# A change to a kernel

A Trainium2 kernel in Tile. Each change is traced through the code before it is run; then its result is given, and at the end why.

## The inputs

From the reference program:

~~~python
D_MODEL = 1024
BATCH = 1
SEQ = 256
DEPTH = 1
F32 = jnp.float32
MEM_LEN = 256
DIFF_HEADS = 8
DIFF_HEAD_DIM = 64
DIFF_V_DIM = 2 * DIFF_HEAD_DIM
ROPE_THETA = 500000.0
ROT_DIM = DIFF_HEAD_DIM // 4
Q_BLOCK = 128
GDN_HEADS = 8
GDN_HEAD_DIM = 128
CONV_WIDTH = 4
CHUNK = 64
MEM_HEADS = 4
MEM_HEAD_DIM = D_MODEL // MEM_HEADS
N_EXPERTS = 32
TOP_K = 4
EXPERT_FF = D_MODEL
SWIGLU_LIMIT = 7.0
SWIGLU_ALPHA = 1.702
EXPERT_BLOCK = 128
DEEPNORM_ALPHA = (2 * DEPTH) ** 0.25
DEEPNORM_BETA = (8 * DEPTH) ** -0.25
DIFF_QK_W = DIFF_HEADS * 2 * DIFF_HEAD_DIM
DIFF_V_W = DIFF_HEADS * DIFF_V_DIM
GDN_W = GDN_HEADS * GDN_HEAD_DIM
IN_SPLITS = (DIFF_QK_W, DIFF_QK_W, DIFF_V_W, GDN_W, GDN_W, GDN_W, GDN_W,
             GDN_HEADS, GDN_HEADS, D_MODEL, D_MODEL)
IN_PROJ_W = 3 * DIFF_QK_W + 4 * GDN_W + 2 * GDN_HEADS + 2 * D_MODEL
kernel_name = "hybrid_diffattn_gdn_moe_deepnorm"
~~~

The reference program's inputs, by name, type and shape:

~~~text
x: float32 [1, 256, 1024]
mem: float32 [1, 256, 1024]
positions: int32 [1, 256]
w_in: float32 [1, 1024, 9232]
diff_lambda_q1: float32 [1, 64]
diff_lambda_k1: float32 [1, 64]
diff_lambda_q2: float32 [1, 64]
diff_lambda_k2: float32 [1, 64]
diff_subln_g: float32 [1, 128]
w_diff_o: float32 [1, 1024, 1024]
gdn_conv_w: float32 [1, 4, 3072]
gdn_A_log: float32 [1, 8]
gdn_dt_bias: float32 [1, 8]
gdn_norm_g: float32 [1, 128]
w_gdn_o: float32 [1, 1024, 1024]
w_mix_o: float32 [1, 1024, 1024]
ln1_g: float32 [1, 1024]
ln1_b: float32 [1, 1024]
w_cq: float32 [1, 1024, 1024]
w_ck: float32 [1, 1024, 1024]
w_cv: float32 [1, 1024, 1024]
w_co: float32 [1, 1024, 1024]
ln2_g: float32 [1, 1024]
ln2_b: float32 [1, 1024]
w_router: float32 [1, 1024, 32]
b_router: float32 [1, 32]
w_exp_in: float32 [1, 32, 1024, 2048]
b_exp_in: float32 [1, 32, 2048]
w_exp_out: float32 [1, 32, 1024, 1024]
b_exp_out: float32 [1, 32, 1024]
ln3_g: float32 [1, 1024]
ln3_b: float32 [1, 1024]
~~~

## The kernel

This version passes the check below. Parts that the changes do not touch are left out, as marked.

~~~python
import math
from contextlib import ExitStack
import numpy as np
import concourse.bacc as bacc
import concourse.bass as bass
import concourse.tile as tile
from concourse import mybir
from concourse.bass_utils import run_bass_kernel_spmd
from concourse.masks import make_identity
from concourse._compat import with_exitstack
F32 = mybir.dt.float32
F32R = mybir.dt.float32r
BF16 = mybir.dt.bfloat16
I32 = mybir.dt.int32
U32 = mybir.dt.uint32
AF = mybir.ActivationFunctionType
OP = mybir.AluOpType
AX = mybir.AxisListType
P = 128
D = 1024
T = 256
NT = T // P
KT = D // P
E = 32
CAP = 64
HD = 8
NB = (2, 3, 3)
NRING = (3, 3, 3)
NG = 2
ND = 4
DP = 8
ALPHA = 2.0 ** 0.25
LAMBDA_INIT = 0.8 - 0.6 * math.exp(0.0)
NEG = -1.0e30
BIG = 3.0e38
ROPE_THETA = 500000.0
ROT = 16
DQ, DK, DV, GQ, GK, GV, GZ, GB, GA, GTA, GTB = (
    0, 1024, 2048, 3072, 4096, 5120, 6144, 7168, 7176, 7184, 8208)
@with_exitstack
def layer_kernel(ctx, tc, a, out, dbg=None):
    nc = tc.nc
    dbg = dbg or {}
    def probe(name, src):
        if name in dbg:
            nc.sync.dma_start(dbg[name], src)
    PSUM = bass.MemoryType.PSUM
    left, right = ExitStack(), ExitStack()
    def pool(stack, name, bufs=1, side="left"):
        return stack.enter_context(tc.tile_pool(name=name, bufs=bufs, side=side, reuse_waits="tile"))
    stP = ExitStack()
    pg = stP.enter_context(tc.tile_pool(name="pg", bufs=NB[0], space=PSUM))
    pj = stP.enter_context(tc.tile_pool(name="pj", bufs=NB[1], space=PSUM))
    pp = stP.enter_context(tc.tile_pool(name="pp", bufs=NB[2], space=PSUM))
    keep = pool(ctx, "keep")
    ring = pool(ctx, "ring", bufs=NRING[0])
    def gbank(name):
        return pg.tile([P, 512], F32, tag="pg", name=name)
    def jbank(name):
        return pj.tile([P, 512], F32, tag="pj", name=name)
    def bank(name):
        return pp.tile([P, 512], F32, tag="pp", name=name)
    def v4(ps):
        return ps.rearrange("p (u c) -> p u c", u=4)
    def v2(ps, n=2):
        return ps.rearrange("p (u c) -> p u c", u=2)
# ... lines 67 to 75 left out
    def wchunk(view, name, parts=1):
        w = ring.tile([P, 8, 512], F32, tag="ring", name=name)
        n = 512 // parts
        for c in range(0, 512, n):
            nc.sync.dma_start(w[:, :, c:c + n], view[:, :, c:c + n])
        return w
    def sq(name, half):
        return a[name][0].rearrange("(k p) n -> p k n", p=P)[:, :, half * 512:half * 512 + 512]
    def split_load(dst, src, name):
        h, l = dst
        raw = ring.tile([P, KT, T], F32, tag="ring", name=name + "raw")
        for q in range(2):
            ks = slice(4 * q, 4 * q + 4)
            nc.sync.dma_start(raw[:, ks], src[:, ks])
            if q == 0 and name == "xT":
                nc.sync.dma_start(feat, a["feat"])
        for q in range(2):
            ks = slice(4 * q, 4 * q + 4)
# ... lines 94 to 96 left out
    def hl_tile(p, tag, name):
        t = p.tile([P, 2, 8, T], F32R, tag=tag, name=name)
        return t[:, 0], t[:, 1]
    feat = wk.tile([P, 8 * 16 + 96 + 2], F32, name="feat")
# ... lines 101 to 103 left out
    rows = tp.tile([P, 16 + 256], F32, tag="u", name="rows")
    alog, dtb = rows[:, 0:8], rows[:, 8:16]
    lamv = rows[:, 16:272].rearrange("p (i d) -> p i d", i=4)
    posi = wk.tile([P, NT], I32, name="posi")
    xT = hl_tile(A0, "xT", "xT")
    xraw = split_load(xT, a["xT"], "xT")
    ws0 = [wchunk(w_in[0], "w_g00", 2)]
    nc.sync.dma_start(rows, a["rows"].to_broadcast([P, 16 + 256]))
    nc.sync.dma_start(posi, a["positions"].rearrange("o (t p) -> p (o t)", p=P))
    upper = wk.tile([P, P], F32, name="upper")
    nc.sync.dma_start(upper, a["masks"][:, 0:P])
    msk = mk.tile([P, 3 * P + 7 * 32], F32, name="msk")
    nc.sync.dma_start(msk, a["masks"][:, P:])
    ident = keep.tile([P, P], F32, name="ident")
    make_identity(nc, ident)
    iota_s = keep.tile([P, T], F32, name="iota_s")
    nc.gpsimd.iota(iota_s, pattern=[[1, T]], base=0, channel_multiplier=0,
                   allow_small_or_imprecise_dtypes=True)
    Gt = keep.tile([P, NT, E], F32, name="Gt")
    posm = keep.tile([P, NT, E], F32, name="posm")
    cnt_i = keep.tile([1, E], I32, name="cnt_i")
    ones = wk.tile([P, P], F32, name="ones")
    nc.gpsimd.memset(ones, 1.0)
    def rsqrt(p, v, n, tag, steps=3):
        h = p.tile([P, n], I32, tag=tag + "h", name=tag + "h")
        nc.vector.tensor_scalar(h, v.bitcast(I32), 1, None, op0=OP.arith_shift_right)
        s = p.tile([P, n], I32, tag=tag + "s", name=tag + "s")
        nc.vector.tensor_scalar(s, h, -1.0, float(0x5F3759DF), op0=OP.mult, op1=OP.add)
        y = s.bitcast(F32)
        t = p.tile([P, n], F32, tag=tag + "t", name=tag + "t")
        r = p.tile([P, n], F32, tag=tag + "r", name=tag + "r")
# ... lines 135 to 143 left out
    abT = tp.tile([16, T], F32, tag="th", name="abT")
# ... lines 145 to 148 left out
    ab = wk.tile([P, NT, 16], F32, name="ab")
    nc.vector.tensor_copy(ab, ps_ab2[:, 0:32].rearrange("p (t n) -> p t n", t=NT))
    nc.vector.tensor_scalar(convw, convw, 0.5, None, op0=OP.mult)
    def split(raw, shape, name):
        h = hl.tile(shape, F32R, tag="wh", name=name + "h")
        l = hl.tile(shape, F32R, tag="wl", name=name + "l")
        nc.scalar.activation(h, raw, AF.Copy)
        nc.vector.tensor_tensor(l, raw, h, op=OP.subtract)
        return h, l
    def proj_fm(ps, src, w, cb, name):
        h, l = split(w[:, :, cb * P:(cb + 1) * P], [P, KT, P], f"{name}{cb}")
        for k in range(KT):
            nc.tensor.matmul(ps, h[:, k, :], src[0][:, k, :], start=k == 0, stop=False)
            nc.tensor.matmul(ps, h[:, k, :], src[1][:, k, :], start=False, stop=False)
            nc.tensor.matmul(ps, l[:, k, :], src[0][:, k, :], start=False, stop=k == KT - 1)
# ... lines 164 to 177 left out
    def fm_chunk(src, view, name, half, done):
        w = wchunk(view, f"w_{name}{half}")
        def part(pr):
            ps = jbank(f"ps_{name}{half}{pr}")
            for j in range(2):
                proj_fm(ps[:, j * T:(j + 1) * T], src, w, pr * 2 + j, f"w{name}{half}")
            j0 = half * 4 + pr * 2
            done(slice(j0, j0 + 2), v2(ps))
        return [lambda: part(0), lambda: part(1)]
    def fm_pairs(src, view, name, done):
        for half in range(2):
            for part in fm_chunk(src, view(half), name, half, done):
                part()
    def gate_chunk(c):
        i, half = c // 2, c % 2
        return fm_chunk(xT, w_in[14 + c], f"gt{i}", half, lambda js, ps: nc.scalar.activation(
            gates[i][:, js, :], ps, AF.Tanh, scale=0.5))
    goT = hl_tile(A0, "goT", "goT")
    gates = [A0.tile([P, 8, T], F32, tag=f"gate{i}", name=f"gate{i}") for i in range(2)]
# ... lines 197 to 199 left out
    def split_evac(dst, hs, ts, ps, scale, name):
        h, l = dst[0][:, hs, ts], dst[1][:, hs, ts]
        nc.scalar.activation(h, ps, AF.Copy, scale=scale)
        nc.vector.scalar_tensor_tensor(l, ps, scale, h, op0=OP.mult, op1=OP.subtract)
    B32 = [slice(32 * b, 32 * b + 32) for b in range(4)]
    def cmask(i):
        return msk[:, None, 3 * P + 32 * i:3 * P + 32 * i + 32].to_broadcast([P, 4, 32])
    def c4(ps):
        return ps[:, 0:128].rearrange("p (u c) -> p u c", u=4)
    def turn(dst, src):
        nc.vector.transpose(dst.rearrange("p u c -> p (u c)"), src.rearrange("p u c -> p (u c)"))
    def diag(ps, l, r):
        for u in range(4):
            for b in range(4):
                nc.tensor.matmul(ps[B32[b], u * 32:u * 32 + 32], l[B32[b], u, :], r[B32[b], u, :],
                                 start=True, stop=True, tile_position=(32 * b, 32 * b))
    units = [(hl_, c) for hl_ in range(2) for c in range(2)]
    marks = []
    def gdn_proj(g, extra=()):
        res = []
        ws = [ws0.pop() if ws0 else wchunk(w_in[2 * g], f"w_g{g}0"), wchunk(w_in[2 * g + 1], f"w_g{g}1")]
        for i in range(3):
            dst = gp.tile([P, 2, T], F32, tag="qkv"[i] + "T", bufs=2, name=f"{'qkv'[i]}T{g}")
            u = tp.tile([P, 2, T], F32, tag="u", name=f"u{g}{i}")
# ... lines 224 to 235 left out
            th = tp.tile([P, 2, T], F32, tag="th", name=f"th{g}{i}")
# ... lines 237 to 241 left out
        zs = gp.tile([P, NT, 2 * P], F32, tag="zs", bufs=2, name=f"zs{g}")
# ... lines 243 to 248 left out
    def gdn_chain(g, QT, KTt, VT, zs):
        H = [2 * g, 2 * g + 1]
        Hs = slice(2 * g, 2 * g + 2)
        ps_n = gbank(f"ps_n{g}")
        for i, src in enumerate((QT, KTt)):
            s2 = tp.tile([P, 2, T], F32, tag="th", name=f"s2_{i}{g}")
# ... lines 255 to 260 left out
        ss = gp.tile([P, 2, NT, 2], F32, tag="ss", name=f"ss{g}")
# ... lines 262 to 265 left out
        bk = gp.tile([P, NT, 2], F32, tag="bk", name=f"bk{g}")
        nc.vector.tensor_tensor(bk, beta[:, :, Hs], rk, op=OP.mult)
        bk2 = gp.tile([P, NT, 2], F32, tag="bk2", name=f"bk2{g}")
        nc.vector.tensor_tensor(bk2, bk, rk, op=OP.mult)
        nbkg = gp.tile([P, 2], F32, tag="nbkg", name=f"nbkg{g}")
        nc.vector.scalar_tensor_tensor(nbkg, bk2[:, 1, :], -1.0, eG[:, 1, Hs], op0=OP.mult, op1=OP.mult)
        psT = gbank(f"psT{g}")
        for u, (hh, c) in enumerate(units):
            gcol = gdec[:, c, H[hh]:H[hh] + 1]
            sl = psT[:, u * P:(u + 1) * P]
            nc.tensor.matmul(sl, gcol.to_broadcast([P, P]), upper, start=True, stop=False)
            nc.tensor.matmul(sl, identb, m_decT, start=False, stop=True)
        qkT = gp.tile([P, 4, P], F32, tag="qkT", name=f"qkT{g}")
# ... lines 279 to 282 left out
        for u, (hh, c) in enumerate(units):
            gcol = gdec[:, c, H[hh]:H[hh] + 1]
            sl = psD[:, u * P:(u + 1) * P]
            nc.tensor.matmul(sl, gcol.to_broadcast([P, P]), upper, start=True, stop=False)
            nc.tensor.matmul(sl, identb, m_dec, start=False, stop=True)
        L = gp.tile([P, 4, P], F32, tag="L", name=f"L{g}")
# ... lines 289 to 298 left out
        Lc, Rc, Tc = (gp.tile([P, 4, 32], F32, tag=n, name=f"{n}{g}") for n in ("Lc", "Rc", "Tc"))
        for b in range(4):
            if b % 2:
                nc.vector.tensor_copy(Lc[B32[b]], L[B32[b], :, B32[b]])
            else:
                nc.scalar.activation(Lc[B32[b]], L[B32[b], :, B32[b]], AF.Copy)
        turn(Rc, Lc)
# ... lines 306 to 309 left out
        R = gp.tile([P, 4, P], F32, tag="R", name=f"R{g}")
# ... lines 311 to 314 left out
        kx = gp.tile([P, 4, P], F32, tag="kx", name=f"kx{g}")
        for u, (hh, c) in enumerate(units):
            s = eGl[:, 0, H[hh]:H[hh] + 1] if c == 0 else nbkg[:, hh:hh + 1]
            nc.scalar.activation(kx[:, u, :], ps_k[:, u * P:(u + 1) * P], AF.Copy, scale=s)
        ps_v = gbank(f"ps_v{g}")
        for u, (hh, c) in enumerate(units):
            nc.tensor.transpose(ps_v[:, u * P:(u + 1) * P], VT[:, hh, c * P:(c + 1) * P], ident)
        vb = gp.tile([P, 4, P], F32, tag="vb", name=f"vb{g}")
# ... lines 323 to 330 left out
        for n in range(4):
            p1 = gbank(f"p1_{g}_{n}")
            diag(p1, Lc, Rc)
            W = gp.tile([P, 4, 32], F32, tag="W", name=f"W{g}_{n}")
# ... lines 335 to 346 left out
        W = gp.tile([P, 4, 32], F32, tag="W", name=f"W{g}_4")
# ... lines 348 to 361 left out
        T6 = gp.tile([P, 4, 64], F32, tag="T6", name=f"T6{g}")[0:64]
# ... lines 363 to 365 left out
        W6 = gp.tile([P, 4, 64], F32, tag="W6", name=f"W6{g}")[0:64]
# ... lines 367 to 371 left out
        go = gp.tile([P, NT, 2, P], F32, tag="go", name=f"go{g}")
# ... lines 373 to 378 left out
        vw = gp.tile([P, 4, P], F32, tag="vw", name=f"vw{g}")
# ... lines 380 to 386 left out
        S = gp.tile([P, 2, P], F32, tag="T6", name=f"S{g}")
# ... lines 388 to 397 left out
        v1 = gp.tile([P, 2, P], F32, tag="W6", name=f"v1{g}")
# ... lines 399 to 407 left out
        gss = gp.tile([P, NT, 2], F32, tag="gss", name=f"gss{g}")
        for c in range(NT):
            for hh in range(2):
                j = tp.tile([P, P], F32, tag="same", bufs=1, name=f"gj{g}{c}{hh}")
                nc.scalar.activation(j, go[:, c, hh, :], AF.Square, accum_out=gss[:, c, hh:hh + 1])
        rq2 = gp.tile([P, NT, 2], F32, tag="rq2", name=f"rq2{g}")
# ... lines 414 to 417 left out
        gsc = gp.tile([P, NT, 2], F32, tag="gsc", name=f"gsc{g}")
# ... lines 419 to 428 left out
    def diff_v(g2):
        w = wchunk(w_in[12 + g2], f"w_dv{g2}")
        dv = dp.tile([P, NT, 512], F32, tag="dv", bufs=1, name=f"dv{g2}")
        pss = proj_tm(xT, w, 0, 512, f"dv{g2}")
        for t in range(NT):
            nc.scalar.activation(dv[:, t], pss[t], AF.Copy)
        return dv
    def diff_qk(g):
        w = wchunk(w_in[8 + g], f"w_d{g}")
        dT = dp.tile([P, 4, T], F32, tag="dT", bufs=1, name=f"dT{g}")
        pss = proj_tm(xT, w, 0, 512, f"d{g}")
        for t in range(NT):
            nm = f"d{g}{t}"
            tok = dp.tile([P, 512], F32, tag="tok", name="tok" + nm)
            nc.scalar.activation(tok, pss[t], AF.Copy)
            v = tok.rearrange("p (g d) -> p g d", d=64)
            t1, t2 = v[:, :, 0:8], v[:, :, 8:16]
            cb = cos[:, t, None, :].to_broadcast([P, 8, 8])
            sb = sin[:, t, None, :].to_broadcast([P, 8, 8])
            r4 = dp.tile([P, 4, 8, 8], F32, tag="r4", bufs=1, name="r4" + nm)
            nc.vector.tensor_tensor(r4[:, 0], t1, cb, op=OP.mult)
# ... lines 450 to 461 left out
    def diff_attn(g, dT, dv):
        do = dp.tile([P, NT, 2, P], F32, tag="do", bufs=1, name=f"do{g}")
        dss = dp.tile([P, NT, 2], F32, tag="dss", bufs=1, name=f"dss{g}")
        for hh in range(2):
            h = 2 * g + hh
            ex = dp.tile([P, 2, 2, T], F32, tag="ex", name=f"ex{h}")
            mx = dp.tile([P, 2, 2], F32, tag="mx", name=f"mx{h}")
            se = dp.tile([P, 2, 2], F32, tag="se", name=f"se{h}")
            for c in range(2):
                ps = bank(f"ps_s{h}{c}")
                rows = slice(c * 64, c * 64 + 64)
                q, k = dT[rows, hh], dT[rows, 2 + hh]
                nc.tensor.matmul(ps[:, 0:P], q[:, 0:P], k[:, 0:P], start=True, stop=False)
                nc.tensor.matmul(ps[:, 0:P], identb, m_causal, start=False, stop=True)
# ... lines 476 to 494 left out
            pT = dp.tile([P, 3, P], F32, tag="pT", name=f"pT{h}")
# ... lines 496 to 501 left out
            for t in range(NT):
                j = tp.tile([P, P], F32, tag="same", bufs=1, name=f"dj{h}{t}")
# ... lines 504 to 514 left out
    with tc.issue_after(marks[1].ins), tc.issue_after(marks[0].ins):
        beta = wk.tile([P, NT, HD], F32, name="beta")
        gdec = wk.tile([P, NT, HD], F32, name="gdec")
# ... lines 518 to 520 left out
        spx = wk.tile([P, NT, HD], F32, name="spx")
        spa = wk.tile([P, NT, HD], F32, name="spa")
        spu = wk.tile([P, NT, HD], F32, name="spu")
        nc.vector.tensor_tensor(spx, ab[:, :, 8:16], dtb[:, None, :].to_broadcast([P, NT, HD]), op=OP.add)
        nc.vector.tensor_scalar(spa, spx, -1.0, None, op0=OP.mult)
        nc.vector.tensor_tensor(spa, spa, spx, op=OP.min)
# ... lines 527 to 534 left out
        nc.vector.scalar_tensor_tensor(gdec, spx, 0.0, gdec, op0=OP.max, op1=OP.add)
        nc.vector.scalar_tensor_tensor(gdec, gdec, -1.0, alog[:, None, :].to_broadcast([P, NT, HD]),
                                       op0=OP.mult, op1=OP.mult)
        ps_c = gbank("ps_c")
# ... lines 539 to 541 left out
        Gc = wk.tile([P, NT, HD], F32, name="Gc")
        Gn = wk.tile([P, NT, HD], F32, name="Gn")
        eG = wk.tile([P, NT, HD], F32, name="eG")
        eGl = wk.tile([P, NT, HD], F32, name="eGl")
# ... lines 546 to 551 left out
        identb = wk.tile([P, P], BF16, name="identb")
        nc.scalar.activation(identb, ident, AF.Copy)
        addm = wk.tile([P, 3, P], BF16, name="addm")
# ... lines 555 to 557 left out
        lprod = tp.tile([P, 2, 64], F32, tag="th", name="lprod")
        nc.vector.tensor_tensor(lprod[:, 0, :], lamv[:, 0, :], lamv[:, 1, :], op=OP.mult)
        nc.vector.tensor_tensor(lprod[:, 1, :], lamv[:, 2, :], lamv[:, 3, :], op=OP.mult)
        lsum = wk.tile([P, 2], F32, name="lsum")
        nc.vector.tensor_reduce(lsum, lprod, axis=AX.X, op=OP.add)
        nc.scalar.activation(lsum, lsum, AF.Exp)
        nlam = wk.tile([P, 1], F32, name="nlam")
# ... lines 565 to 567 left out
        posf = wk.tile([P, NT], F32, name="posf")
        nc.vector.tensor_copy(posf, posi)
        invf = np.power(np.float32(ROPE_THETA), -np.arange(0, ROT, 2, dtype=np.float32) / np.float32(ROT))
        ang = wk.tile([P, NT, 8], F32, name="ang")
        for i in range(8):
            nc.vector.tensor_scalar(ang[:, :, i], posf, float(invf[i]), None, op0=OP.mult)
        rr = wk.tile([P, NT, 8], F32, name="rr")
        rn = wk.tile([P, NT, 8], F32, name="rn")
        MAGIC = 12582912.0
        TWO_PI = 2.0 * math.pi
# ... lines 578 to 588 left out
        PI_LO = 3.1415925
        nc.vector.tensor_scalar(rr, rr, PI_LO, -PI_LO, op0=OP.min, op1=OP.max)
        nc.vector.tensor_scalar(rn, rn, PI_LO, -PI_LO, op0=OP.min, op1=OP.max)
        sin = wk.tile([P, NT, 8], F32, name="sin")
        cos = wk.tile([P, NT, 8], F32, name="cos")
# ... lines 594 to 596 left out
    for g in range(4):
# ... lines 598 to 602 left out
        if g < 3:
            cur = gdn_proj(g + 1, gate_chunk(g) if g < NG else ())
    for c in range(NG, 4):
        for part in gate_chunk(c):
# ... lines 607 to 614 left out
    def load_ln(name, p, tag):
        gb = p.tile([P, 2, D], F32, tag=tag, bufs=1, name=name + "_gb")
        nc.gpsimd.dma_start(gb[:, 0], a[name + "_g"].to_broadcast([P, D]))
        nc.gpsimd.dma_start(gb[:, 1], a[name + "_b"].to_broadcast([P, D]))
        return gb
    memT = hl_tile(mp_, "memT", "memT")
    xt = mp_.tile([P, NT, D], F32, tag="xt", name="xt")
    nc.gpsimd.dma_start(xt, a["x"][0].rearrange("(t p) d -> p t d", p=P))
    wr = mp_.tile([P, KT, E], F32, name="wr")
    br = mp_.tile([P, E], F32, name="br")
    wrs = mp_.tile([P, 2, E], F32, name="wrs")
    wrb = mp_.tile([P, KT, E], F32, name="wrb")
    lsum = mp_.tile([P, E], F32, name="lsum_r")
    lshift = mp_.tile([P, E], F32, name="lshift")
    lgx = mp_.tile([P, NT, E + 4], F32, name="lgx")
    m8 = mp_.tile([P, NT, 8], F32, name="m8")
    Mk = mp_.tile([P, NT, E], F32, name="Mk")
    rest = mp_.tile([P, NT, E + 4], F32, name="rest")
    nm = mp_.tile([P, NT], F32, name="nm")
    s4 = mp_.tile([P, NT], F32, name="s4")
    mT = hl_tile(mq_, "mT", "mT")
    mkT = mq_.tile([P, 8, T], F32, name="mkT")
    ln1 = load_ln("ln1", mq_, "ln")
    def merge_a(js, ps):
        nc.vector.scalar_tensor_tensor(gates[0][:, js, :], gates[0][:, js, :], 1.0, ps, op0=OP.add, op1=OP.mult)
    def merge_b(js, ps):
        g0, g1 = gates[0][:, js, :], gates[1][:, js, :]
        nc.vector.scalar_tensor_tensor(g1, g1, 1.0, ps, op0=OP.add, op1=OP.mult)
        nc.vector.tensor_tensor(g0, g0, g1, op=OP.add)
        split_evac(mT, js, slice(0, T), g0, 0.5, "mT")
# ... lines 645 to 648 left out
    ring2 = pool(ctx, "ring2", bufs=NRING[1])
    x2 = late.tile([P, NT, D], F32, name="x2")
    acc = late.tile([P, NT, D], F32, name="acc")
    ln2T = late.tile([P, KT, 2], F32, name="ln2T")
    nc.gpsimd.dma_start(ln2T, a["ln2_T"])
    def moments(p, halves, tag):
        mv = p.tile([P, NT, 2], F32, tag="ln_mv", name=tag + "_mv")
        for t in range(NT):
            nc.vector.bn_aggr(mv[:, t], halves[:, t].rearrange("p a b -> p (a b)"))
        ve = p.tile([P, NT], F32, tag="ln_ve", name=tag + "_ve")
        nc.vector.tensor_scalar(ve, mv[:, :, 1], 1e-5, None, op0=OP.add)
        rs = rsqrt(p, ve, NT, "ln")
        nb = p.tile([P, NT], F32, tag="ln_nb", name=tag + "_nb")
        nc.vector.scalar_tensor_tensor(nb, mv[:, :, 0], -1.0, rs, op0=OP.mult, op1=OP.mult)
        return rs, nb
    def residual(src, wname, res, dst, done=None):
        st = wk.tile([P, NT, 2, 6], F32, tag="ln_st", name=wname + "st")
# ... lines 666 to 677 left out
    def turned(src, half, done):
        for t in range(NT):
            ps = bank(f"ps_turn{t}")
            for u in range(4):
                k = half * 4 + u
                nc.tensor.transpose(ps[:, u * P:(u + 1) * P], src[:, t, k * P:(k + 1) * P], ident)
            done(slice(half * 4, half * 4 + 4), slice(t * P, (t + 1) * P), v4(ps))
# ... lines 685 to 695 left out
    mv_ = mq_.tile([P, NT, D], F32, tag="ln", name="mv_")
# ... lines 697 to 704 left out
    b1 = late.tile([3 * E, 2 * D], BF16, name="b1")
    sel3 = late.tile([3 * E, E], BF16, name="sel3")
    braw = ring2.tile([3 * E, 2 * D], F32, tag="ring2", name="braw")
    for i in range(3):
        rows = slice(i * E, (i + 1) * E)
        nc.gpsimd.dma_start(braw[rows, :], a["b_exp_in"][0])
        nc.scalar.activation(sel3[rows, :], ident[rows, rows], AF.Copy)
    nc.scalar.activation(b1, braw, AF.Copy)
    for i in (1, 2):
        for j in range(i, 3):
            rows = slice(j * E, (j + 1) * E)
            nc.vector.tensor_tensor(braw[rows, :], braw[rows, :], b1[rows, :], op=OP.subtract)
            nc.scalar.activation(b1[rows, :], braw[rows, :], AF.Copy)
    nc.gpsimd.dma_start(wr, a["w_router"][0].rearrange("(k p) e -> p k e", p=P))
    nc.gpsimd.dma_start(br, a["b_router"].to_broadcast([P, E]))
    nc.vector.tensor_tensor(wrb, wr, ln2T[:, :, 1:2].to_broadcast([P, KT, E]), op=OP.mult)
    nc.vector.tensor_tensor(wr, wr, ln2T[:, :, 0:1].to_broadcast([P, KT, E]), op=OP.mult)
    nc.vector.tensor_reduce(wrs[:, 0], wr.rearrange("p k e -> p e k"), axis=AX.X, op=OP.add)
    nc.vector.tensor_reduce(wrs[:, 1], wrb.rearrange("p k e -> p e k"), axis=AX.X, op=OP.add)
# ... lines 724 to 728 left out
    cqT = mp_.tile([P, 8, T], F32, tag="xt", name="cqT")
    coT = hl_tile(mp_, "memT", "coT")
    def cross(h):
# ... lines 732 to 736 left out
        mx = tp.tile([P, 2], F32, tag="cmx", name=f"cmx{h}")
        se = tp.tile([P, 2], F32, tag="cse", name=f"cse{h}")
        ex = tp.tile([P, 2, T], F32, tag="u", name=f"cex{h}")
# ... lines 740 to 751 left out
        pT = tp.tile([P, 2, T], F32, tag="th", name=f"cpT{h}")
# ... lines 753 to 766 left out
    x2T = mp_.tile([P, 8, T], F32, tag="xt", name="x2T")
    ps_lg = [gbank(f"ps_lg{t}") for t in range(NT)]
    def router(half):
        turned(x2, half, lambda ks, ts, ps: nc.scalar.activation(x2T[:, ks, ts], ps, AF.Copy))
        for t in range(NT):
            for k in range(half * 4, half * 4 + 4):
                nc.tensor.matmul(ps_lg[t][:, 0:E], x2T[:, k, t * P:(t + 1) * P], wr[:, k, :], start=k == 0,
                                 stop=k == KT - 1)
# ... lines 775 to 803 left out
    nc.vector.reciprocal(s4, s4)
    nc.vector.tensor_tensor(Gt, Gt, s4[:, :, None].to_broadcast([P, NT, E]), op=OP.mult)
    nc.vector.tensor_copy(cnt_i, ps[0:1, 128:128 + E])
    probe("Gt", Gt)
# ... lines 808 to 811 left out
    pg = ctx.enter_context(tc.tile_pool(name="pg2", bufs=2, space=PSUM))
    pp = ctx.enter_context(tc.tile_pool(name="pp2", bufs=4, space=PSUM))
    px = ctx.enter_context(tc.tile_pool(name="px2", bufs=2, space=PSUM))
    stE = ExitStack()
    md = pool(stE, "md", bufs=2, side="right")
    ring3 = pool(ctx, "ring3")
    RINGS = [(ring2, "ring2")] * 3 + [(ring, "ring"), (ring3, "r0"), (ring3, "r1"), (ring, "ring"), (ring, "ring"),
                                      (ring3, "r2"), (ring3, "r3")]
    nslot, last = [0], [None]
    def slot(shape, name):
        p, tag = RINGS[nslot[0] % len(RINGS)]
        nslot[0] += 1
        return p.tile(shape, F32, tag=tag, name=name)
    def fetch(dst, view):
        with tc.issue_after(last[0].ins) if last[0] and nslot[0] <= len(RINGS) else ExitStack():
            last[0] = nc.sync.dma_start(dst, view)
    def echunk(shape, view, name, parts=1):
        w = slot(shape, name)
        r = shape[1] // parts
        for k in range(0, shape[1], r):
            fetch(w[:, k:k + r], view[:, k:k + r])
        return w
    w1v = a["w_exp_in"][0].rearrange("e (c k p) n -> e c p k n", k=2, p=P)
    w2v = a["w_exp_out"][0].rearrange("e (c k p) n -> e c p k n", k=4, p=P)
    def w1_views(e):
        return [([P, 2, 2 * D], w1v[e, c]) for c in range(4)]
    def w2_views(e):
        return [([P, 4, D], w2v[e, c]) for c in range(2)]
    BRANCH = (mybir.EngineType.PE, mybir.EngineType.DVE, mybir.EngineType.Activation)
    class Main:
        n, J, W = CAP, 2, 512
        def gate(self, name):
            return gbank(name)
        def bank(self, name):
            return bank(name)
        def tile(self, name):
            return md.tile([P, self.W], F32, tag="h", bufs=3, name=name)
    class Extra(Main):
        n, J, W = 32, 4, 256
        def gate(self, name):
            return px.tile([P, 512], F32, tag="px", name=name)
        bank = gate
        def tile(self, name):
            return md.tile([P, self.W], F32, tag="hx", bufs=3, name=name)
    main, extra = Main(), Extra()
    def gather(v, xg, oh, n, name):
        per = min(KT, 512 // n)
        for k0 in range(0, KT, per):
            ps = v.bank(name + f"p{k0}")
            for k in range(k0, k0 + per):
                for t in range(NT):
                    nc.tensor.matmul(ps[:, (k - k0) * n:(k - k0 + 1) * n], x2[:, t, k * P:(k + 1) * P],
                                     oh[:, t, :], start=t == 0, stop=t == NT - 1)
            for k in range(k0, k0 + per):
                sl = ps[:, (k - k0) * n:(k - k0 + 1) * n]
                if k % 2:
                    nc.vector.tensor_scalar(xg[:, k], sl, ln2T[:, k, 0:1], ln2T[:, k, 1:2], op0=OP.mult, op1=OP.add)
                else:
                    nc.scalar.activation(xg[:, k], sl, AF.Identity, scale=ln2T[:, k, 0:1], bias=ln2T[:, k, 1:2])
    def expert_in(v, e, xg, chunks, nm):
        n, W = v.n, v.W
        ps2 = v.gate("pgt" + nm), v.gate("pup" + nm)
        sel = sel3[:, e:e + 1].to_broadcast([3 * E, n])
        for i, ps in enumerate(ps2):
            for j in range(v.J):
                nc.tensor.matmul(ps[j * n:(j + 1) * n, :W], sel, b1[:, i * D + j * W:i * D + (j + 1) * W],
                                 start=True, stop=False)
        for c, w in enumerate(chunks):
            for i, ps in enumerate(ps2):
                for kk in range(2):
                    for j in range(v.J):
                        nc.tensor.matmul(ps[j * n:(j + 1) * n, :W], xg[:, 2 * c + kk, :],
                                         w[:, kk, i * D + j * W:i * D + (j + 1) * W],
                                         start=False, stop=c == 3 and kk == 1)
        return ps2
    def expert_act(v, ps2, at, nm):
        W = v.W
        pgt, pup = ps2[0][:, :W], ps2[1][:, :W]
        hg, th, hu = v.tile("hg" + nm), v.tile("th" + nm), v.tile("hu" + nm)
        nc.vector.tensor_scalar(hg, pgt, 7.0, None, op0=OP.min)
        nc.scalar.activation(th, hg, AF.Tanh, scale=0.851)
        nc.vector.scalar_tensor_tensor(hg, th, 1.0, hg, op0=OP.add, op1=OP.mult)
        nc.vector.tensor_scalar(hu, pup, 7.0, -7.0, op0=OP.min, op1=OP.max)
        nc.vector.scalar_tensor_tensor(hu, hu, 1.0, hg, op0=OP.add, op1=OP.mult)
        pt = v.bank("pt" + nm)
        for u in range(W // P):
            nc.tensor.transpose(pt[:, u * P:(u + 1) * P], hu[:, u * P:(u + 1) * P], ident)
        nc.scalar.activation(at, pt[:, :W], AF.Copy, scale=0.5)
    def expert_out(v, at, w2, swap, nm):
        n, J, W = v.n, v.J, v.W
        U = W // P
        at = at.rearrange("p (u c) -> p u c", c=P)
        py = v.bank("py" + nm)
        for c, w in enumerate(w2):
            for kk in range(4):
                k = 4 * c + kk
                for j in range(J):
                    hf = J - 1 - j if swap else j
                    nc.tensor.matmul(py[j * n:(j + 1) * n, :W], at[:, k % U, (k // U) * n:(k // U + 1) * n],
                                     w[:, kk, hf * W:(hf + 1) * W], start=k == 0, stop=k == KT - 1)
        return py[:, :W]
    def add_out(v, ct, y, rows, t, cols, nm):
        pc = v.bank(f"pc{t}" + nm)[:, :cols.stop - cols.start]
        nc.tensor.matmul(pc, ct[rows, t * P:(t + 1) * P], y[rows], start=True, stop=True)
        nc.vector.tensor_tensor(acc[:, t, cols], acc[:, t, cols], pc, op=OP.add)
    def gate_rows(v, og, ct, nm):
        ps = v.bank("pct" + nm)
        for t in range(NT):
            nc.tensor.transpose(ps[:, t * P:(t + 1) * P], og[:, t], ident)
        nc.vector.tensor_copy(ct, ps[:, :T])
    def extra_in(e, w1, base, at, ct, nm):
        n, J = extra.n, extra.J
        oh = md.tile([P, NT, n], F32, tag="ohx", bufs=1, name="oh" + nm)
        og = extra.tile("og" + nm)
        og4 = og.rearrange("p (t j n) -> p t j n", t=NT, j=J)
        xg = md.tile([P, KT, n], F32, tag="xgx", bufs=1, name="xg" + nm)
        nc.vector.tensor_tensor(oh, posm[:, :, e:e + 1].to_broadcast([P, NT, n]),
                                iota_s[:, None, base:base + n].to_broadcast([P, NT, n]), op=OP.is_equal)
        for t in range(NT):
            nc.vector.tensor_tensor(og4[:, t], oh[:, t, None, :].to_broadcast([P, J, n]),
                                    Gt[:, t, e:e + 1, None].to_broadcast([P, J, n]), op=OP.mult)
        gather(extra, xg, oh, n, "xg" + nm)
        gate_rows(extra, og.rearrange("p (t s) -> p t s", t=NT), ct, nm)
        ps2 = expert_in(extra, e, xg, w1, nm)
        expert_act(extra, ps2, at, nm)
    def extra_out(at, ct, w2, nm):
        extra_add(expert_out(extra, at, w2, False, nm), ct, nm)
    def extra_add(py, ct, nm):
        n, J, W = extra.n, extra.J, extra.W
        y = extra.tile("y" + nm)
        nc.scalar.activation(y, py, AF.Copy)
        for t in range(NT):
            for j in range(J):
                add_out(extra, ct, y, slice(j * n, (j + 1) * n), t, slice(j * W, (j + 1) * W), nm)
    def extra_tiles(nm):
        return (md.tile([P, 256], F32, tag="atx", bufs=1, name="at" + nm),
                md.tile([P, T], F32, tag="ctx", bufs=1, name="ct" + nm))
    def overflow_in(e, cnt, w1, w2):
        state = extra_tiles(f"x{e}")
        with tc.If(cnt > CAP):
            with tc.If(cnt > CAP + 32):
                for base in range(CAP + 32, T, 32):
                    nm = f"x{e}_{base}"
                    extra_in(e, w1, base, *state, nm)
                    extra_out(*state, w2, nm)
            extra_in(e, w1, CAP, *state, f"x{e}")
        return state
    def overflow_again(e):
        cnt = nc.values_load(cnt_i[0:1, e:e + 1], engines=BRANCH + (mybir.EngineType.Pool,))
        def again(nm, shape, view):
            w = ring3.tile(shape, F32, tag="r3", name="again" + nm)
            nc.gpsimd.dma_start(w, view)
            return w
        def block(base):
            nm = f"z{e}_{base}"
            state = extra_tiles(nm)
            extra_in(e, (again(nm, s, w) for s, w in w1_views(e)), base, *state, nm)
            py = expert_out(extra, state[0], (again(nm, s, w) for s, w in w2_views(e)), False, nm)
            extra_add(py, state[1], nm)
        with tc.If(cnt > CAP):
            block(CAP)
            with tc.If(cnt > CAP + 32):
                for base in range(CAP + 32, T, 32):
                    block(base)
    def overflow_out(e, cnt, state, w2):
        with tc.If(cnt > CAP):
            extra_out(*state, w2, f"x{e}")
    def prepare(pr):
        e = 2 * pr
        oh = md.tile([P, NT, 2, CAP], F32, tag="oh2", bufs=1, name=f"oh{pr}")
        og = md.tile([P, NT, 3, CAP], F32, tag="og2", bufs=1, name=f"og{pr}")
        for t in range(NT):
            nc.vector.tensor_tensor(oh[:, t], posm[:, t, e:e + 2, None].to_broadcast([P, 2, CAP]),
                                    iota_s[:, None, 0:CAP].to_broadcast([P, 2, CAP]), op=OP.is_equal)
        xg = md.tile([P, KT, 2 * CAP], F32, tag="xg", bufs=1, name=f"xg{pr}")
        gather(main, xg, oh.rearrange("p t n s -> p t (n s)"), 2 * CAP, f"xg{pr}")
        for t in range(NT):
            nc.vector.tensor_tensor(og[:, t, 0:2], oh[:, t], Gt[:, t, e:e + 2, None].to_broadcast([P, 2, CAP]),
                                    op=OP.mult)
            nc.vector.tensor_copy(og[:, t, 2], og[:, t, 0])
        return xg, og
    nxt = prepare(0)
    def acc_start():
        gb = slot([P, 3, D], "ln2_b2")
        fetch(gb[:, 0], a["ln2_g"].to_broadcast([P, D]))
        fetch(gb[:, 1], a["ln2_b"].to_broadcast([P, D]))
        ln2, b2 = gb[:, 0:2], gb[:E, 2]
        fetch(b2, a["b_exp_out"][0])
        ps = bank("ps_gT")
        for t in range(NT):
            nc.tensor.transpose(ps[:E, t * P:(t + 1) * P], Gt[:, t], ident)
        gT = main.tile("gT")[:E, :T]
        nc.scalar.activation(gT, ps[:E, :T], AF.Copy)
        for t in range(NT):
            nc.vector.scalar_tensor_tensor(acc[:, t], x2[:, t], ALPHA, ln2[:, 0], op0=OP.mult, op1=OP.mult)
            nc.vector.scalar_tensor_tensor(acc[:, t], ln2[:, 1], ALPHA, acc[:, t], op0=OP.mult, op1=OP.add)
            for half in range(2):
                hs = slice(half * 512, half * 512 + 512)
                ps = bank(f"ps_b2{t}{half}")
                nc.tensor.matmul(ps, gT[:, t * P:(t + 1) * P], b2[:, hs], start=True, stop=True)
                nc.vector.tensor_tensor(acc[:, t, hs], acc[:, t, hs], ps, op=OP.add)
    for pr in range(E // 2):
        xg, og = nxt
        Y = [md.tile([P, 512], F32, tag=f"Y{i}", bufs=1, name=f"Y{i}_{pr}") for i in range(2)]
        for i in range(2):
            e = 2 * pr + i
            w1 = [echunk(sh, view, f"w1_{e}_{c}") for c, (sh, view) in enumerate(w1_views(e))]
            w2 = [echunk(sh, view, f"w2_{e}_{c}", 4 if (e, c) == (E - 1, 1) else 1) for c, (sh, view) in enumerate(w2_views(e))]
            nm = f"{e}"
            cnt = nc.values_load(cnt_i[0:1, e:e + 1], engines=BRANCH)
            ps2 = expert_in(main, e, xg[:, :, i * CAP:(i + 1) * CAP], w1, nm)
            state = overflow_in(e, cnt, w1, w2) if e >= ND else None
            at = main.tile("at" + nm)
            expert_act(main, ps2, at, nm)
            py = expert_out(main, at, w2, i == 1, nm)
            for j in range(2):
                rows = slice(j * CAP, (j + 1) * CAP)
                if e == E - 1 and j == 0:
                    nc.vector.tensor_copy(Y[j ^ i][rows, :], py[rows, :])
                else:
                    nc.scalar.activation(Y[j ^ i][rows, :], py[rows, :], AF.Copy)
            if i == 1:
                cts = [md.tile([P, T], F32, tag=f"ct{j}", bufs=1, name=f"ct{j}_{pr}") for j in range(2)]
                for j in range(2):
                    gate_rows(main, og[:, :, j:j + 2].rearrange("p t a s -> p t (a s)"), cts[j], f"{pr}_{j}")
                if pr + 1 < E // 2:
                    nxt = prepare(pr + 1)
            if e == 0:
                acc_start()
            if e >= ND:
                overflow_out(e, cnt, state, w2)
        for t in range(NT):
            for half in range(2):
                add_out(main, cts[half], Y[half], slice(0, P), t, slice(half * 512, half * 512 + 512), f"{half}_{pr}")
        if pr == DP:
            for e in range(ND):
                overflow_again(e)
    ln3 = slot([P, 2, D], "ln3")
    nc.sync.dma_start(ln3[:, 0], a["ln3_g"].to_broadcast([P, D]))
    nc.sync.dma_start(ln3[:, 1], a["ln3_b"].to_broadcast([P, D]))
    st = md.tile([P, NT, 2, 6], F32, tag="ln_st", bufs=1, name="ln3st")
    for half in range(2):
        for t in range(NT):
            nc.vector.bn_stats(st[:, t, half], acc[:, t, half * 512:half * 512 + 512])
    rs, nb = moments(md, st, "ln3")
    for t in range(NT):
        for half in range(2):
            hs = slice(half * 512, half * 512 + 512)
            y = acc[:, t, hs]
            nc.scalar.activation(y, y, AF.Identity, scale=rs[:, t:t + 1], bias=nb[:, t:t + 1])
            nc.vector.tensor_tensor(y, y, ln3[:, 0, hs], op=OP.mult)
            nc.vector.tensor_tensor(y, y, ln3[:, 1, hs], op=OP.add)
            nc.sync.dma_start(out[0, t * P:(t + 1) * P, hs], y)
    stE.close()
def masks():
    p, f = np.arange(P)[:, None], np.arange(P)[None]
    q, c = p % 32, np.arange(32)[None]
    def level(s):
        return (q // (2 * s) == c // (2 * s)) & (q // s % 2 == 0) & (c // s % 2 == 1)
    low1 = (q // 2 == c // 2) & (q % 2 == 1) & (c % 2 == 0)
    parts = [f >= p, f < p, f >= p, f > p, q == c, -1 * level(1), -1 * low1] + [level(s) for s in (2, 4, 8, 16)]
    return np.ascontiguousarray(np.concatenate([np.asarray(m, np.float32) for m in parts], 1))
_PLAIN = ["x", "positions", "w_diff_o", "w_gdn_o", "w_mix_o", "ln1_g", "ln1_b", "w_cq", "w_ck", "w_cv", "w_co",
          "ln2_g", "ln2_b", "w_router", "b_router", "w_exp_in", "b_exp_in", "w_exp_out", "b_exp_out", "ln3_g",
          "ln3_b"]
def layout(inputs):
    arr = {n: np.ascontiguousarray(inputs[n]) for n in _PLAIN}
    fm = lambda v, n: np.ascontiguousarray(v.T.reshape(KT, P, n).transpose(1, 0, 2))
    arr["xT"] = fm(np.asarray(inputs["x"])[0], T)
    arr["memT"] = fm(np.asarray(inputs["mem"])[0], T)
    arr["ln2_T"] = fm(np.concatenate([inputs["ln2_g"], inputs["ln2_b"]]), 2)
    arr["masks"] = masks()
    cw = np.asarray(inputs["gdn_conv_w"])[0]
    w = np.asarray(inputs["w_in"])[0]
    c = lambda o, g: np.arange(o + 256 * g, o + 256 * g + 256)
    cols = []
    for g in range(4):
        cols += [c(GQ, g), c(GK, g), c(GV, g), c(GZ, g)]
    for g in range(4):
        cols += [c(DQ, g), c(DK, g)]
    cols += [np.arange(DV, DV + D), np.arange(GTA, GTA + 2 * D)]
    cols = np.concatenate(cols)
    arr["w_in"] = np.ascontiguousarray(w[:, cols].reshape(KT, P, 18, 512).transpose(2, 1, 0, 3))
    arr["feat"] = np.ascontiguousarray(np.concatenate([
        w[:, GB:GB + 16].reshape(KT, P, 16).transpose(1, 0, 2).reshape(P, 128),
        cw.reshape(4, 24, P).transpose(2, 1, 0).reshape(P, 96),
        np.asarray(inputs["gdn_norm_g"]).T, np.asarray(inputs["diff_subln_g"]).T], 1))
    arr["rows"] = np.ascontiguousarray(np.concatenate([np.asarray(inputs[n]) for n in (
        "gdn_A_log", "gdn_dt_bias", "diff_lambda_q1", "diff_lambda_k1", "diff_lambda_q2", "diff_lambda_k2")], 1))
    return arr
def build(arr, dbg_shapes=None):
    nc = bacc.Bacc("TRN2", target_bir_lowering=False, num_devices=1)
    a = {n: nc.dram_tensor(f"in_{n}_dram", v.shape, mybir.dt.from_np(v.dtype), kind="ExternalInput").ap()
         for n, v in arr.items()}
    out = nc.dram_tensor("out_0_dram", (1, T, D), F32, kind="ExternalOutput").ap()
    dbg = {n: nc.dram_tensor(f"dbg_{n}", s, F32, kind="ExternalOutput").ap()
           for n, s in (dbg_shapes or {}).items()}
    with tile.TileContext(nc) as tc:
        layer_kernel(tc, a, out, dbg)
    return nc
def kernel(**inputs):
    arr = layout(inputs)
    nc = build(arr)
    r = run_bass_kernel_spmd(nc, [{f"in_{n}_dram": v for n, v in arr.items()}], core_ids=[0])
    return r.results[0]["out_0_dram"]
~~~

## The check

Each version is built for the chip and then run in the instruction-level simulator with its race detector on. The run must end, and the outputs must be finite and agree with the reference within bounds. A version can fail by a data race, a semaphore race, a deadlock, NaN or inf, wrong values, a read of memory that it has not written, or a refusal by the build. The simulator fills memory that was never written with NaN and refuses most reads of bytes that still belong to an earlier tile. Tile gives a tile its slot at its first write; tiles of one tag take their slots in the order in which the code first writes them, while other ready work may be reordered; a deadlock over slots is found when the kernel is built. The race detector takes semaphore waits and drains, with what follows from them, as order. Queue order serves between TensorE's matmuls and transposes, except in the row-tile case below; on another engine it does not order a compute instruction's write after an earlier compute instruction's read, whatever the distance. It also counts as data races, when nothing orders them, two engines on one PSUM bank and 32-partition quadrant, reads included; two matmuls from different row tiles of one tiling mode into one bank and quadrant; and two Pool instructions in which different Q7 cores both read or both write the same 16 partitions, the cores being counted from each operand's start partition. A wait on an engine's compute instruction covers its earlier compute instructions. Most reads of SBUF or PSUM bytes last written under another tensor's name are refused, padding included.

## Change 1, to the kernel above

~~~diff
--- before.py
+++ after.py
@@ -1012,6 +1012,10 @@
                 nc.vector.tensor_tensor(acc[:, t, hs], acc[:, t, hs], ps, op=OP.add)
     for pr in range(E // 2):
         xg, og = nxt
+        if pr == E // 2 - 1:
+            ln3 = slot([P, 2, D], "ln3")
+            nc.sync.dma_start(ln3[:, 0], a["ln3_g"].to_broadcast([P, D]))
+            nc.sync.dma_start(ln3[:, 1], a["ln3_b"].to_broadcast([P, D]))
         Y = [md.tile([P, 512], F32, tag=f"Y{i}", bufs=1, name=f"Y{i}_{pr}") for i in range(2)]
         for i in range(2):
             e = 2 * pr + i
@@ -1026,14 +1030,12 @@
             py = expert_out(main, at, w2, i == 1, nm)
             for j in range(2):
                 rows = slice(j * CAP, (j + 1) * CAP)
-                if e == E - 1 and j == 0:
-                    nc.vector.tensor_copy(Y[j ^ i][rows, :], py[rows, :])
-                else:
-                    nc.scalar.activation(Y[j ^ i][rows, :], py[rows, :], AF.Copy)
-            if i == 1:
+                nc.scalar.activation(Y[j ^ i][rows, :], py[rows, :], AF.Copy)
+            if i == (pr < E // 2 - 1):
                 cts = [md.tile([P, T], F32, tag=f"ct{j}", bufs=1, name=f"ct{j}_{pr}") for j in range(2)]
                 for j in range(2):
                     gate_rows(main, og[:, :, j:j + 2].rearrange("p t a s -> p t (a s)"), cts[j], f"{pr}_{j}")
+            if i == 1:
                 if pr + 1 < E // 2:
                     nxt = prepare(pr + 1)
             if e == 0:
@@ -1046,9 +1048,6 @@
         if pr == DP:
             for e in range(ND):
                 overflow_again(e)
-    ln3 = slot([P, 2, D], "ln3")
-    nc.sync.dma_start(ln3[:, 0], a["ln3_g"].to_broadcast([P, D]))
-    nc.sync.dma_start(ln3[:, 1], a["ln3_b"].to_broadcast([P, D]))
     st = md.tile([P, NT, 2, 6], F32, tag="ln_st", bufs=1, name="ln3st")
     for half in range(2):
         for t in range(NT):
~~~

### Trace

**Step 1. The diff, hunk by hunk.**
- Hunk 1: on the last trip, `pr == E // 2 - 1` (pr = 15), `ln3 = slot([P, 2, D], "ln3")` and its two `nc.sync.dma_start` loads are written before the `Y` tiles and the weights of e = 30. It touches `nslot`, the `RINGS` rotation, the sync queue and one weight slot.
- Hunk 2a: the evacuation of `py` for e = 31, j = 0 moves from `nc.vector.tensor_copy` to `nc.scalar.activation(..., AF.Copy)`. It touches tags `Y0`/`Y1` and a `pp` bank.
- Hunk 2b: the `cts` tiles and `gate_rows` run under `i == (pr < E // 2 - 1)`. It touches tags `ct0`, `ct1`, a `pp` bank and `og`. `prepare(pr + 1)` stays under `i == 1`.
- Hunk 3: the old `ln3` slot and loads after the loop are removed.

**Step 2. Which slot does `ln3` get now?**
`slot` takes `RINGS[nslot[0] % len(RINGS)]`. The list has 10 entries: 0 to 2 are `ring2`, 3 is `ring`, 4 and 5 are `r0` and `r1`, 6 and 7 are `ring`, 8 and 9 are `r2` and `r3`.

Each expert calls `echunk` six times: four from `w1_views`, two from `w2_views`. `parts=4` only splits the fetches; `slot` is called once per chunk. `acc_start` takes one more after e = 0. `overflow_again` uses `ring3.tile(... tag="r3")` and does not advance `nslot`.

First trips: e = 0 takes 0 to 5, `ln2_b2` takes 6, e = 1 takes 7 to 12. A middle trip, e = 16, starts at 7 + 6·15 = 97. Expert 29 starts at 175 and ends at 180.

Before the change, e = 30 took 181 to 186, e = 31 took 187 to 192, and `ln3` took 193, index 3, pool `ring`. After it, `ln3` takes 181, index 1, pool `ring2`. Expert 30 takes 182 to 187 and expert 31 takes 188 to 193.

The shape fits: `[P, 2, D]` is 8 KiB per partition, below the 16 KiB of a `[P, 2, 2 * D]` chunk in the same tag.

**Step 3. How long does that slot stay held?**
The readers of `ln3` are `nc.vector.tensor_tensor(y, y, ln3[:, 0, hs], op=OP.mult)` and the add after it, in the final loop. Those act on `acc` after `bn_stats` and `moments`. `bn_stats` reads `acc` after `add_out` of pr = 15, which reads `Y` written from both e = 30 and e = 31. So `ln3` can be released only after the output of e = 31 exists.

**Step 4. How many `ring2` slots does e = 31 need at once?**
The tag has `bufs=NRING[1]`, which is 3. Expert 31 maps as follows.
- w1 chunk 0: 188, index 8, `r2`.
- w1 chunk 1: 189, index 9, `r3`.
- w1 chunk 2: 190, index 0, `ring2`.
- w1 chunk 3: 191, index 1, `ring2`.
- w2 chunk 0: 192, index 2, `ring2`.
- w2 chunk 1: 193, index 3, `ring`.

So three `ring2` tiles belong to e = 31, while `ln3` occupies one of three slots. Question: can chunk 190 or 191 be given up before 192 is loaded?

The main path alone would permit it: `expert_in` reads `w1`, and only later `expert_out` reads `w2`. But e = 31 is at least `ND` = 4, so `overflow_in(e, cnt, w1, w2)` is written too. Inside it, under `tc.If(cnt > CAP)` and `tc.If(cnt > CAP + 32)`, stands `extra_in(e, w1, base, *state, nm)` and then `extra_out(*state, w2, nm)`, for bases 96, 128, ..., 224. After the inner block comes `extra_in(e, w1, CAP, ...)`, which reads every w1 chunk again. The block therefore reads 190 and 191 both before and after reads of 192.

Runtime counts do not matter, since the instructions are in the program whichever branch is taken.

**Step 5. Is there a cycle?**
The fetch of 192 needs a `ring2` slot. The holders at that point are `ln3`, 190 and 191. Each release depends on all accessors of its tile.
- 190 and 191 are released after the `If` of `overflow_in`, whose last `extra_in` reads them.
- That `If` contains `expert_out` reading 192, so it cannot finish before 192 is written.
- `ln3` is released after the final normalisation, which needs `py` of e = 31, whose `expert_out` also reads 192.

All three possible sources of a slot wait on 192. A different slot choice does not help: the count is four live tiles against three slots, whether slots are handed out in rotation or from a free pool. The first-write order 181, 182, 190, 191, 192 is fixed within the tag.

Could 192 be written before 190 or 191? The tag's order of first writes forbids it, and the block needs all three anyway.

**Step 6. Did the earlier version have the same pressure?**
There the e = 31 chunks in `ring2` were also 190, 191 and 192, by then w1 chunk 3, w2 chunk 0 and w2 chunk 1. Three tiles held three slots. `ln3` was in `ring` at 193, after every chunk, and could wait there for an earlier release. So the count of three was exactly used up, and the move adds the fourth.

For e = 30 after the change, only 182 (w1 chunk 0) is in `ring2`; with `ln3` that is two, so e = 30 goes through.

**Step 7. Hunk 2a.**
`py` is fp32 in PSUM and `Y` is fp32 in SBUF; the Trainium skill's PSUM page lets ScalarE read PSUM at any dtype aligned to its element size. Rows 0 to 63 and 64 to 127 are both written, to `Y[1]` and `Y[0]` for i = 1, as on other pairs. Dependencies of the tiles give the waits. Closed.

**Step 8. Hunk 2b.**
For pr = 0 to 14 the test is `i == True`, so `cts` is built at i = 1. For pr = 15 it is `i == False`, so at i = 0, once. The `og` of pair 15 was written by `prepare(15)` at the end of pair 14, all three planes, so `og[:, :, j:j + 2]` is written before the read. `ct0` and `ct1` have one buffer each; pair 14's readers, the `add_out` calls, come earlier in code and depend on nothing of pair 15. `cts` remains bound at the final `add_out`. Closed.

**Step 9. Hunk 3.**
The removed loads have the same names and views in hunk 1, and both halves of `ln3` are written there. No other reader existed. No wait is lost beyond those Tile derives.

**Step 10. Weighing.**
The left-out lines do not decide: slot counting and `overflow_in` are printed whole. The cycle of step 5 holds on every schedule and is met during the build, ahead of any numeric result. The forecast is that slot allocation for the w2 chunk 0 of expert 31 finds no releasable `ring2` slot and the build reports a deadlock.

Verdict before the run: it deadlocks (chance of passing: 4 in 100).

### Result

The version deadlocked.

~~~text
DeadlockException: Deadlock detected!
Tile w2_31_0_43802 (needed by I-43803, InstDMACopy from kernel.py::827) is waiting for a slot of tag 'ring2' of pool 'ring2' (bufs=3); all of that tag's slots are held by ln3_42605, w1_31_2_43798, w1_31_3_43800.
If the tiles on a line above must be live at the same time, raise bufs= for their tag or give some of them another tag.
  line 1113, in kernel: nc = build(arr)
  line 1108, in build: with tile.TileContext(nc) as tc:
~~~

## Trying a fix

Step 5 found it: `w2_31_0` is tile 192, and the holders `ln3`, `w1_31_2` and `w1_31_3` are tiles 181, 190 and 191, against `bufs=3`. `ln3` needs a slot outside `ring2` without shifting the rotation; `ring` gives expert 31 only one tile then.

~~~diff
--- before.py
+++ after.py
@@ -1014,5 +1014,5 @@
         xg, og = nxt
         if pr == E // 2 - 1:
-            ln3 = slot([P, 2, D], "ln3")
+            ln3 = ring.tile([P, 2, D], F32, tag="ring", name="ln3")
             nc.sync.dma_start(ln3[:, 0], a["ln3_g"].to_broadcast([P, D]))
             nc.sync.dma_start(ln3[:, 1], a["ln3_b"].to_broadcast([P, D]))
~~~

Expert 30 takes 181 to 186 and expert 31 takes 187 to 192. `ring2` then holds only 190, 191 and 192 for expert 31. In `ring`, `ln3`, 183 and 186 fill three slots; 187 waits for 183, whose readers all belong to expert 30 and need only tiles already written. The new risk is that fuller `ring`, but it closes no cycle. The 8 KiB tile fits its tag, and the other hunks look sound. Chance of passing: 92 in 100.

The patched version passed the check.

The run confirms the forecast, though not on a chip. The patch cures the fault for the check and keeps each part of the change. It gives up some prefetch: `w1_31_0` waits for a chunk of expert 30, where before the change it could take one of expert 29. "without shifting the rotation" asks too much: `ln3` needs only a slot outside `ring2`, in a tag that still has a slot for each later weight tile. `ring` has three slots; a one-slot tag of `ring3` such as `r0` would block the next chunk of that tag. No run tested hunks 2a and 2b alone. No other printed place needs mending.

## Why change 1 failed

The deciding rule is Tile's: tiles of one tag share `bufs` slots, and each slot is held until its tile's last access, reads inside an `If` included. Before the change these lines were protected by position: `ln3` was written after the last weight chunk, in `ring`, so no later tile of its tag had to be written while it was held.

On a chip. The build stops while the instructions are being ordered, so no program exists and nothing reaches a chip.

The trace in hindsight. The forecast was right, and by the right cause. Steps 2 to 5 decided it, and they hold: the recount puts expert 29 at 175 to 180, the original `ln3` at 193 in `ring`, and the inner bases at 96 to 224. No deciding step rested on left-out lines. Steps 7 and 8 were closed by argument; the patched version contains both hunks and passed, which agrees with them but tests neither alone.

To carry over. When a long-lived tile is moved earlier in a rotation of shared slots, recompute which pool and tag it lands in. At each point up to its last reader, count it with the tiles of that tag that must be live at the same time, and compare the count with `bufs`. Include reads inside conditional blocks in that count.
